# A change to a kernel

A Trainium2 kernel in Tile. Each change is traced through the code before it is run; then its result is given, and at the end why.

## The inputs

From the reference program:

~~~python
D_MODEL = 1024
BATCH = 1
SEQ = 1024
DEPTH = 1
HEAD_DIM = 64
N_Q_HEADS = 8
N_KV_HEADS = 2
GROUP = N_Q_HEADS // N_KV_HEADS
ATTN_WIDTH = N_Q_HEADS * HEAD_DIM
KV_WIDTH = N_KV_HEADS * HEAD_DIM
WINDOW = 128
BLOCK = 128
ROT_DIM = HEAD_DIM // 4
ROPE_THETA = 500000.0
CONV_WIDTH = D_MODEL - ATTN_WIDTH
CONV_K = 3
PROJ_WIDTH = ATTN_WIDTH + 2 * KV_WIDTH + 3 * CONV_WIDTH
MIX_WIDTH = ATTN_WIDTH + CONV_WIDTH
N_KEYS = 128
N_EXPERTS = N_KEYS * N_KEYS
PEER_HEADS = 8
PEER_QDIM = 256
PEER_HALF = PEER_QDIM // 2
PEER_TOPK = 16
PEER_CHUNK = 128
DN_ALPHA = (2.0 * DEPTH) ** 0.25
DN_BETA = (8.0 * DEPTH) ** -0.25
LN_EPS = 1e-5
kernel_name = "hymba_swa_sink_shortconv_peer_deepnorm"
_drawn_inputs = setup_inputs
def setup_inputs(seed: int = 0) -> dict:
    key = jax.random.key(seed)
    ks = jax.random.split(key, 20)
    f32 = jnp.float32
    nrm = lambda k, shape, scale: jax.random.normal(k, shape, f32) * scale
    x = jax.random.normal(ks[0], (BATCH, SEQ, D_MODEL), f32)
    offs = jax.random.randint(ks[1], (BATCH, 1), 0, 1024, dtype=jnp.int32)
    positions = (jnp.arange(SEQ, dtype=jnp.int32)[None, :] + offs).astype(jnp.int32)
    return {
        "x": x,
        "positions": positions,
        "w_in": nrm(ks[2], (DEPTH, D_MODEL, PROJ_WIDTH), D_MODEL ** -0.5),
        "b_in": nrm(ks[3], (DEPTH, PROJ_WIDTH), 0.02),
        "attn_sinks": nrm(ks[4], (DEPTH, N_Q_HEADS), 0.5),
        "conv_w": nrm(ks[5], (DEPTH, CONV_K, CONV_WIDTH), CONV_K ** -0.5),
        "w_out": nrm(ks[6], (DEPTH, MIX_WIDTH, D_MODEL), MIX_WIDTH ** -0.5 * DN_BETA),
        "b_out": nrm(ks[7], (DEPTH, D_MODEL), 0.02),
        "ln1_g": 1.0 + nrm(ks[8], (DEPTH, D_MODEL), 0.02),
        "ln1_b": nrm(ks[9], (DEPTH, D_MODEL), 0.02),
        "w_pq": nrm(ks[10], (DEPTH, D_MODEL, PEER_HEADS * PEER_QDIM), D_MODEL ** -0.5),
        "sub_keys1": nrm(ks[11], (DEPTH, N_KEYS, PEER_HALF), PEER_HALF ** -0.5),
        "sub_keys2": nrm(ks[12], (DEPTH, N_KEYS, PEER_HALF), PEER_HALF ** -0.5),
        "u_experts": nrm(ks[13], (DEPTH, N_EXPERTS, D_MODEL), D_MODEL ** -0.5),
        "v_experts": nrm(ks[14], (DEPTH, N_EXPERTS, D_MODEL), (PEER_HEADS * PEER_TOPK) ** -0.5 * DN_BETA),
        "ln2_g": 1.0 + nrm(ks[15], (DEPTH, D_MODEL), 0.02),
        "ln2_b": nrm(ks[16], (DEPTH, D_MODEL), 0.02),
    }
def setup_inputs(seed=0):
    import zlib
    import numpy as np
    out = dict(_drawn_inputs(seed))
    spreads = {}
    factors = {'b_in': 4.243,
     'attn_sinks': 8.0,
     'b_out': 3.563,
     'ln1_g': 2.957,
     'ln1_b': 2.812,
     'sub_keys1': 2.698,
     'sub_keys2': 2.703,
     'u_experts': 2.924,
     'ln2_g': 2.865,
     'ln2_b': 2.858}
    for name, (base, spread) in spreads.items():
        noise = np.random.default_rng([zlib.crc32(name.encode()), seed]).standard_normal(out[name].shape)
        drawn = base * np.exp(spread * noise) if base else spread * noise
        out[name] = __import__('jax').numpy.asarray(drawn.astype(out[name].dtype))
    for name, factor in factors.items():
        out[name] = (out[name] * factor).astype(out[name].dtype)
    return out
~~~

## The kernel

This version passes the check below.

~~~python
import math
from contextlib import ExitStack
import numpy as np
import concourse.bacc as bacc
import concourse.bass as bass
import concourse.tile as tile
from concourse import mybir
from concourse.bass_utils import run_bass_kernel_spmd
from concourse.masks import make_identity
from concourse._compat import with_exitstack
F32 = mybir.dt.float32
F32R = mybir.dt.float32r
F16 = mybir.dt.float16
BF16 = mybir.dt.bfloat16
I32 = mybir.dt.int32
U32 = mybir.dt.uint32
AF = mybir.ActivationFunctionType
ALU = mybir.AluOpType
AX = mybir.AxisListType
PS = bass.MemoryType.PSUM
DR = bass.MemoryType.DRAM
P = 128
T = 1024
D = 1024
NJ = D // P
NB = T // P
HD = 64
NQH = 8
NH = 8
TOPK = 16
ROT = 16
ALPHA = 2.0 ** 0.25
EPS = 1e-5
NEG = -1.0e30
LOW = -3.0e38
MAGIC = 12582912.0
INV_FREQ = [float(np.float32(500000.0 ** (-i / ROT))) for i in range(0, ROT, 2)]
GROUPS = [[0, 1], [2, 3], [4, 5], [6, 7]]
DENSE = [0, 1, 2, 3, 4]
ROWS = [5, 6, 7]
D0 = DENSE[0]
ND = len(DENSE)
TD = ND * P
HALVES = [256, TD - 256] if TD > 512 else [TD]
NMAX = max(len(g) for g in GROUPS) * P
NC = 128
QUAD = 4
TG = 32
OT = 8
HB = 64
GSCALE = 2.0 ** 15
NGATHER = 4
TK = 6
ORDER = (0, 1)
AHEAD = 8
NW = 5
WIDTH = [TOPK // (a + 1) for a in range(TOPK)]
START = [sum(WIDTH[:a]) for a in range(TOPK)]
NCAND = sum(WIDTH)
def _pieces(value, bits, count):
    out = []
    for i in range(count - 1):
        m, e = math.frexp(value)
        p = math.ldexp(math.floor(m * 2 ** bits), e - bits)
        out.append(p)
        value -= p
    out.append(float(np.float32(value)))
    return out
@with_exitstack
def block_kernel(ctx: ExitStack, tc: tile.TileContext, d, out):
    nc = tc.nc
    act = nc.scalar.activation
    V = nc.vector
    G = nc.gpsimd
    const = ctx.enter_context(tc.tile_pool(name="const", bufs=1))
    dram = ctx.enter_context(tc.tile_pool(name="dram", bufs=1, space=DR))
    keep = ctx.enter_context(tc.tile_pool(name="keep", bufs=1))
    h1d = dram.tile([NB, P, D], F32, name="h1d")
    hTd = dram.tile([2, P, NJ, TD], F32, name="hTd")
    gd = dram.tile([TD // TG, P, NC, TG], F32, name="gd")
    ident = const.tile([P, P], F32, name="ident")
    make_identity(nc, ident)
    idx, gw, e12 = {}, {}, {}
    def layer_norm(o, src, par, small, sums=None):
        s = small.tile([P, 8], F32, name="lnst", bufs=2)
        junk = small.tile([P, D], F16, name="junk")
        if sums is None:
            act(junk, src, AF.Copy, accum_out=s[:, 0:1])
        else:
            V.tensor_reduce(s[:, 0:1], sums, axis=AX.X, op=ALU.add)
        V.tensor_scalar(s[:, 1:2], s[:, 0:1], -1.0 / D, None, op0=ALU.mult)
        act(junk, src, AF.Square, bias=s[:, 1:2], accum_out=s[:, 2:3])
        V.tensor_scalar(s[:, 3:4], s[:, 2:3], 1.0 / D, EPS, op0=ALU.mult, op1=ALU.add)
        act(s[:, 4:5], s[:, 3:4], AF.Sqrt)
        V.reciprocal(s[:, 5:6], s[:, 4:5])
        V.tensor_tensor(s[:, 6:7], s[:, 5:6], s[:, 5:6], op=ALU.mult)
        V.tensor_tensor(s[:, 6:7], s[:, 6:7], s[:, 3:4], op=ALU.mult)
        V.tensor_scalar(s[:, 6:7], s[:, 6:7], -0.5, 1.5, op0=ALU.mult, op1=ALU.add)
        V.tensor_tensor(s[:, 5:6], s[:, 5:6], s[:, 6:7], op=ALU.mult)
        V.scalar_tensor_tensor(o, src, s[:, 1:2], par[0], op0=ALU.add, op1=ALU.mult)
        V.scalar_tensor_tensor(o, o, s[:, 5:6], par[1], op0=ALU.mult, op1=ALU.add)
    def split(dh, dl, src, eng=nc.vector):
        act(dh, src, AF.Copy)
        eng.tensor_tensor(dl, src, dh.bitcast(F32), op=ALU.subtract)
    ln2d = d["lnp"].rearrange("(o a) e -> o a e", o=1)
    tk = ctx.enter_context(tc.tile_pool(name="tk", bufs=1))
    with ExitStack() as s1:
        p1 = s1.enter_context(tc.tile_pool(name="p1", bufs=1))
        gb = s1.enter_context(tc.tile_pool(name="gb", bufs=1))
        p2 = s1.enter_context(tc.tile_pool(name="p2", bufs=1))
        pk = s1.enter_context(tc.tile_pool(name="pk", bufs=2, space=PS))
        pm = s1.enter_context(tc.tile_pool(name="pm", bufs=2, space=PS))
        pt = s1.enter_context(tc.tile_pool(name="pt", bufs=2, space=PS))
        bias = p1.tile([P, 26], F32, name="bias")
        nc.sync.dma_start(bias, d["bias"])
        def topk16(vals, inds, src, scr, n):
            V.max(vals[:, 0:8], src)
            V.max_index(inds[:, 0:8], vals[:, 0:8], src)
            V.match_replace(scr[:, :n], vals[:, 0:8], src, LOW)
            V.max(vals[:, 8:16], scr[:, :n])
            V.max_index(inds[:, 8:16], vals[:, 8:16], scr[:, :n])
        def tree(m, o):
            V.tensor_tensor(m[:, :, 0:8], m[:, :, 0:8], m[:, :, 8:16], op=ALU.add)
            V.tensor_tensor(m[:, :, 0:4], m[:, :, 0:4], m[:, :, 4:8], op=ALU.add)
            V.tensor_tensor(m[:, :, 0:2], m[:, :, 0:2], m[:, :, 2:4], op=ALU.add)
            V.tensor_tensor(o, m[:, :, 0], m[:, :, 1], op=ALU.add)
        def gates_of_all(tb, e1, e2, g):
            f3 = gb.tile([P, 3, P], F32, name="f3")
            ei = gb.tile([P, P], I32, name="ei")
            V.tensor_copy(f3[:, 0], e1.rearrange("p h k -> p (h k)"))
            V.tensor_copy(ei, e2.rearrange("p h k -> p (h k)"))
            V.tensor_scalar(ei, ei, 7, None, op0=ALU.bitwise_and)
            V.tensor_copy(f3[:, 2], ei)
            V.tensor_tensor(f3[:, 1], e2.rearrange("p h k -> p (h k)"), f3[:, 2], op=ALU.subtract)
            tp = pk.tile([P, 4, P], F32, name="pk")
            for i in range(3):
                nc.tensor.transpose(tp[:, i], f3[:, i], ident)
            nc.tensor.transpose(tp[:, 3], g.rearrange("p h k -> p (h k)"), ident)
            iT = gb.tile([P, 5, P], F16, name="iT", bufs=2)
            act(iT[:, 0:3], tp[:, 0:3], AF.Copy)
            act(iT[:, 3], tp[:, 3], AF.Copy, scale=GSCALE)
            V.scalar_tensor_tensor(iT[:, 4], tp[:, 3], GSCALE, iT[:, 3], op0=ALU.mult, op1=ALU.subtract)
            def wide(o, i, n, step, t0):
                wshp = [P, n, HB // OT, OT]
                V.tensor_tensor(o.rearrange("p n (a t) -> p n a t", t=OT),
                                iT[:, i, t0:t0 + HB].rearrange("p (a t) -> p a t", t=OT)[:, None].to_broadcast(wshp),
                                keys[:, 0:n * step:step, None, :].to_broadcast(wshp), op=ALU.is_equal)
            shp = [P, P, OT]
            for t0 in range(0, P, TG):
                if t0 % HB == 0:
                    da = gb.tile([P, 16, HB], F16, name="da")
                    wide(da, 1, 16, 8, t0)
                    db = gb.tile([P, 3, 8, HB], F16, name="db")
                    wide(db[:, 0], 2, 8, 1, t0)
                    for i in (1, 2):
                        V.tensor_tensor(db[:, i], db[:, 0], iT[:, 2 + i, None, t0:t0 + HB].to_broadcast([P, 8, HB]),
                                        op=ALU.mult)
                st = [gb.tile([P, NC // 2, TG], F32, name="st", bufs=3) for _ in range(2)]
                for t1 in range(t0, t0 + TG, OT):
                    ts = slice(t1, t1 + OT)
                    td = slice(t1 % HB, t1 % HB + OT)
                    def mk(name):
                        return tk.tile(shp, F16, name=name, tag="dec", bufs=4)
                    o1, oh, ol = mk("o1"), mk("oh"), mk("ol")
                    V.tensor_tensor(o1, iT[:, 0, None, ts].to_broadcast(shp), keys, op=ALU.is_equal)
                    for o, i in ((oh, 1), (ol, 2)):
                        V.tensor_tensor(o.rearrange("p (a b) t -> p a b t", b=8),
                                        da[:, :, None, td].to_broadcast([P, 16, 8, OT]),
                                        db[:, i, None, :, td].to_broadcast([P, 16, 8, OT]), op=ALU.mult)
                    for t2 in range(0, OT, 4):
                        ps = pk.tile([P, 4, P], F32, name="pk")
                        for t in range(4):
                            nc.tensor.matmul(ps[:, t], oh[:, :, t2 + t], o1[:, :, t2 + t], start=True, stop=False)
                            nc.tensor.matmul(ps[:, t], ol[:, :, t2 + t], o1[:, :, t2 + t], start=False, stop=True)
                        tt = t1 - t0 + t2
                        for z in range(2):
                            act(st[z][:, :, tt:tt + 4].rearrange("p n t -> p t n"),
                                ps[:, :, z * 64:(z + 1) * 64], AF.Copy, scale=1.0 / GSCALE)
                    yield
                for z in range(2):
                    nc.sync.dma_start(gd[((tb - D0) * P + t0) // TG, :, z * 64:(z + 1) * 64], st[z])
        def product_keys(tb, v16, i16):
            cand = tk.tile([P, NH, NCAND], F32, name="cand")
            for a in range(8):
                w = WIDTH[a]
                V.tensor_tensor(cand[:, :, START[a]:START[a] + w], v16[:, 1, :, 0:w],
                                v16[:, 0, :, a:a + 1].to_broadcast([P, NH, w]), op=ALU.add)
            V.tensor_tensor(cand[:, :, START[8]:], v16[:, 0, :, 8:16],
                            v16[:, 1, :, 0:1].to_broadcast([P, NH, 8]), op=ALU.add)
            sc = tk.tile([P, NH, TOPK], F32, name="sc")
            pi = tk.tile([P, NH, TOPK], U32, name="pi")
            scr = tk.tile([P, P], F32, name="scr2", bufs=2)
            for h in range(NH):
                topk16(sc[:, h], pi[:, h], cand[:, h], scr, NCAND)
                if h % 2:
                    yield
            g = (keep if tb in ROWS else tk).tile([P, NH, TOPK], F32, name=f"g{tb}" if tb in ROWS else "g")
            V.tensor_tensor(g, sc, sc[:, :, 0:1].to_broadcast([P, NH, TOPK]), op=ALU.subtract)
            act(g, g, AF.Exp)
            gs = tk.tile([P, NH], F32, name="gs")
            V.tensor_reduce(gs, g, axis=AX.X, op=ALU.add)
            V.reciprocal(gs, gs)
            V.tensor_tensor(g, g, gs[:, :, None].to_broadcast([P, NH, TOPK]), op=ALU.mult)
            pf = tk.tile([P, NH, TOPK], F16, name="pf")
            V.tensor_copy(pf, pi)
            fi = tk.tile([P, 2, NH, TOPK], F16, name="fi")
            V.tensor_copy(fi, i16)
            df = tk.tile([P, 2, NH, TOPK], F16, name="df")
            V.tensor_copy(df[:, :, :, 0:1], fi[:, :, :, 0:1])
            V.tensor_tensor(df[:, :, :, 1:], fi[:, :, :, 1:], fi[:, :, :, :-1], op=ALU.subtract)
            e1 = tk.tile([P, NH, TOPK], F16, name="e1")
            e2 = tk.tile([P, NH, TOPK], F16, name="e2")
            HH = NH // 2
            for q in range(2):
                hs = slice(q * HH, (q + 1) * HH)
                shp = [P, HH, TOPK, TOPK]
                def mk(name):
                    return tk.tile(shp, F16, name=name, tag="dec", bufs=4)
                x1, x2 = mk("x1"), mk("x2")
                act(x1, df[:, 0, hs, :, None].to_broadcast(shp), AF.Copy)
                act(x2, df[:, 1, hs, :, None].to_broadcast(shp), AF.Copy)
                ge = mk("ge")
                V.tensor_tensor(ge, pf[:, hs, None, :].to_broadcast(shp), thr[:, None].to_broadcast(shp), op=ALU.is_ge)
                V.tensor_tensor(x1, x1, ge, op=ALU.mult)
                tree(x1, e1[:, hs])
                yield
                V.tensor_tensor(ge, ge, dst[:, None].to_broadcast(shp), op=ALU.mult)
                b = tk.tile([P, HH, TOPK], F16, name="b")
                tree(ge, b)
                V.tensor_tensor(b, pf[:, hs], b, op=ALU.subtract)
                yield
                g2 = mk("g2")
                V.tensor_tensor(g2, b[:, :, None, :].to_broadcast(shp), rnk[:, None].to_broadcast(shp), op=ALU.is_ge)
                V.tensor_tensor(x2, x2, g2, op=ALU.mult)
                tree(x2, e2[:, hs])
                yield
            e12[tb] = (e1, e2)
            gw[tb] = g
            if tb in ROWS:
                ef = tk.tile([P, NH, TOPK], F32, name="ef")
                V.scalar_tensor_tensor(ef, e1, 128.0, e2, op0=ALU.mult, op1=ALU.add)
                ix = keep.tile([P, NH * TOPK], I32, name=f"ix{tb}")
                V.tensor_copy(ix, ef.rearrange("p h k -> p (h k)"))
                idx[tb] = ix
            else:
                yield from gates_of_all(tb, e1, e2, g)
        NM = NMAX
        kT = p1.tile([P, 2, P + NM], F32, name="kT")
        utail = p1.tile([P, 4, 2], F32, name="utail")
        V.memset(utail, 0.0)
        vprev = None
        best = {}
        side = iter(())
        loads = []
        def weights(c):
            raw = p2.tile([P, NJ, P], F32, name="raw", tag="raw", bufs=3)
            loads.append(nc.sync.dma_start(raw, d["wall"][c]))
            wh = p2.tile([P, NJ, P], F32R, name="wh", bufs=2)
            wl = p2.tile([P, NJ, P], F32R, name="wl", bufs=2)
            split(wh, wl, raw, G)
            return wh, wl
        def project(c, mov, n, w=None):
            wh, wl = w or weights(c)
            ps = pm.tile([P, 512], F32, name="mm")
            mh, ml = mov
            for j in range(NJ):
                for i, (w, m) in enumerate(((wh, mh), (wh, ml), (wl, mh))):
                    nc.tensor.matmul(ps[:, :n], w[:, j], m[:, j, :n], start=(j == 0 and i == 0),
                                     stop=(j == NJ - 1 and i == 2))
            next(side, None)
            if c % 3:
                for _ in range(1):
                    next(side, None)
            return ps
        def spans(gi):
            blocks = GROUPS[gi]
            return blocks, len(blocks), len(blocks) * P, blocks[0] * P
        def rows_in(gi):
            blocks, nb, n, t0 = spans(gi)
            first = weights(0)
            xh = p2.tile([P, NJ, NM], F32R, name="xh", tag="T", bufs=4)
            xl = p2.tile([P, NJ, NM], F32R, name="xl", tag="T", bufs=4)
            for j in range(0, NJ, 2):
                raw = p2.tile([P, 2, NM], F32, name="rawx", tag="raw", bufs=3)
                nc.sync.dma_start(raw[:, :, :n], d["xT"][:, j:j + 2, t0:t0 + n])
                split(xh[:, j:j + 2, :n], xl[:, j:j + 2, :n], raw[:, :, :n])
            qkv = p1.tile([P, nb, 768], F32, name="qkv", tag="qkv")
            for c in range(6):
                ps = project(c, (xh, xl), n, None if c else first)
                cT = p2.tile([P, NM], F32, name="cT", bufs=2)
                act(cT[:, :n], ps[:, :n], AF.Identity, bias=bias[:, c:c + 1])
                tp = pt.tile([P, 4, P], F32, name="tp")
                for b in range(nb):
                    nc.tensor.transpose(tp[:, b], cT[:, b * P:(b + 1) * P], ident)
                act(qkv[:, :, c * P:(c + 1) * P], tp[:, :nb], AF.Copy)
            return xh, xl, qkv
        def scores(gi, b, qkv):
            tb = GROUPS[gi][b]
            if b == 0 and gi:
                last = P * len(GROUPS[gi - 1])
                V.tensor_copy(kT[:, :, 0:P], kT[:, :, last:last + P])
            qk = qkv[:, b, 0:640].rearrange("p (h e) -> p h e", e=HD)
            ra = p1.tile([P, 10, ROT], F32, name="ra", bufs=2)
            rb = p1.tile([P, 10, ROT], F32, name="rb", bufs=2)
            V.tensor_tensor(ra, qk[:, :, 0:ROT], cs[:, tb:tb + 1].to_broadcast([P, 10, ROT]), op=ALU.mult)
            V.tensor_tensor(rb, qk[:, :, 0:ROT], sn[:, tb:tb + 1].to_broadcast([P, 10, ROT]), op=ALU.mult)
            V.tensor_tensor(qk[:, :, 0:8], ra[:, :, 0:8], rb[:, :, 8:16], op=ALU.subtract)
            V.tensor_tensor(qk[:, :, 8:16], ra[:, :, 8:16], rb[:, :, 0:8], op=ALU.add)
            kd = p1.tile([P, 2, 2, HD], F32, name="kd", bufs=2)
            V.tensor_copy(kd, qk[:, 8:10, None].to_broadcast([P, 2, 2, HD]))
            vn = p1.tile([P, P], F32, name="vn", bufs=3)
            V.tensor_copy(vn, qkv[:, b, 640:768])
            tp = pt.tile([P, 4, P], F32, name="tp")
            for c in range(4):
                nc.tensor.transpose(tp[:, c], qkv[:, b, c * P:(c + 1) * P], ident)
            qT = p1.tile([P, 4, P], F32, name="qT")
            act(qT, tp, AF.Copy, scale=HD ** -0.5)
            tp = pt.tile([P, 4, P], F32, name="tp")
            for c in range(2):
                nc.tensor.transpose(tp[:, c], kd[:, c].rearrange("p a e -> p (a e)"), ident)
            act(kT[:, :, (b + 1) * P:(b + 2) * P], tp[:, 0:2], AF.Copy)
            first = tb == 0
            k0 = P if first else 0
            nk = 2 * P - k0
            nm = p1.tile([P, NQH], F32, name="nm", bufs=2)
            den = p1.tile([P, NQH], F32, name="den", bufs=2)
            S = []
            for hp in range(2):
                s = p1.tile([P, 4, nk], F32, name="S", tag="t4k", bufs=TK)
                sp = [pm.tile([P, 2, 256], F32, name=f"sp{z}", tag="sp", bufs=2) for z in range(2)]
                for z in range(2):
                    nc.tensor.matmul(sp[z][:, :, :nk], identb, maskb[:, None, k0:].to_broadcast([P, 2, nk]),
                                     start=True, stop=False)
                for hh in range(2):
                    pr = 2 * hp + hh
                    for z in range(2):
                        zs = slice(z * HD, (z + 1) * HD)
                        nc.tensor.matmul(sp[z][:, hh, :nk], qT[zs, pr], kT[zs, pr // 2, b * P + k0:(b + 2) * P],
                                         start=False, stop=(hh == 1))
                h0 = 4 * hp
                for z in range(2):
                    V.tensor_reduce(nm[:, h0 + z:h0 + 4:2], sp[z][:, :, :nk], axis=AX.X, op=ALU.max, negate=True)
                V.tensor_tensor(nm[:, h0:h0 + 4], nm[:, h0:h0 + 4], nsinks[:, h0:h0 + 4], op=ALU.min)
                for z in range(2):
                    for hh in range(2):
                        h4 = 2 * hh + z
                        act(s[:, h4], sp[z][:, hh, :nk], AF.Exp, bias=nm[:, h0 + h4:h0 + h4 + 1],
                            accum_out=den[:, h0 + h4:h0 + h4 + 1])
                S.append(s)
            se = p1.tile([P, NQH], F32, name="se", bufs=2)
            V.tensor_tensor(se, sinks, nm, op=ALU.add)
            act(se, se, AF.Exp)
            V.tensor_tensor(den, den, se, op=ALU.add)
            V.reciprocal(den, den)
            return S, den, vn, k0, nk
        def values(b, y, S, den, vn, k0, nk):
            nonlocal vprev
            yh, yl = y
            po = pm.tile([P, NQH, HD], F32, name="po", tag="sp", bufs=2)
            for hp in range(2):
                pT = p1.tile([P, 4, nk], F32, name="pT", tag="t4k", bufs=TK)
                for hh in range(2):
                    tp = pt.tile([P, 2, nk], F32, name="tp")
                    for z in range(2):
                        for kk in range(0, nk, P):
                            nc.tensor.transpose(tp[:, z, kk:kk + P], S[hp][:, 2 * hh + z, kk:kk + P], ident)
                    act(pT[:, 2 * hh:2 * hh + 2], tp, AF.Copy)
                for h4 in range(4):
                    h = 4 * hp + h4
                    vs = slice((h // 4) * HD, (h // 4 + 1) * HD)
                    for kk in range(0, nk, P):
                        vt = vn if kk == nk - P else vprev
                        nc.tensor.matmul(po[:, h], pT[:, h4, kk:kk + P], vt[:, vs],
                                         start=(kk == 0), stop=(kk == nk - P))
            vprev = vn
            ya = p1.tile([P, NQH, HD], F32, name="ya")
            V.tensor_tensor(ya, po, den[:, :, None].to_broadcast([P, NQH, HD]), op=ALU.mult)
            tp = pt.tile([P, 4, P], F32, name="tp")
            for c in range(4):
                nc.tensor.transpose(tp[:, c], ya[:, 2 * c:2 * c + 2].rearrange("p a e -> p (a e)"), ident)
            split(yh[:, 0:4, b * P:(b + 1) * P], yl[:, 0:4, b * P:(b + 1) * P], tp)
        def conv(gi, c, x, y):
            blocks, nb, n, t0 = spans(gi)
            xh, xl = x
            yh, yl = y
            pc = project(10 + c, (xh, xl), n)
            gc = p2.tile([P, NM], F32, name="cT", bufs=2)
            act(gc[:, :n], pc[:, :n], AF.Identity, bias=bias[:, 10 + c:11 + c])
            px = project(14 + c, (xh, xl), n)
            u = p1.tile([P, NM + 2], F32, name="u")
            V.tensor_copy(u[:, 0:2], utail[:, c])
            V.scalar_tensor_tensor(u[:, 2:n + 2], px[:, :n], bias[:, 14 + c:15 + c], gc[:, :n],
                                   op0=ALU.add, op1=ALU.mult)
            V.tensor_copy(utail[:, c], u[:, n:n + 2])
            cv = p1.tile([P, NM], F32, name="cv")
            act(cv[:, :n], u[:, 0:n], AF.Copy, scale=convw[:, c, 0:1])
            for t in (1, 2):
                V.scalar_tensor_tensor(cv[:, :n], u[:, t:t + n], convw[:, c, t:t + 1], cv[:, :n],
                                       op0=ALU.mult, op1=ALU.add)
            pg = project(6 + c, (xh, xl), n)
            V.scalar_tensor_tensor(cv[:, :n], pg[:, :n], bias[:, 6 + c:7 + c], cv[:, :n],
                                   op0=ALU.add, op1=ALU.mult)
            split(yh[:, 4 + c, :n], yl[:, 4 + c, :n], cv[:, :n])
        def mixed(gi, y):
            blocks, nb, n, t0 = spans(gi)
            yh, yl = y
            r = p1.tile([P, nb, D], F32, name="r", tag="r")
            rsum = p1.tile([P, nb, 8], F32, name="rsum", bufs=2)
            with tc.issue_after(loads[-1].ins):
                nc.sync.dma_start(r, d["x"][t0:t0 + n].rearrange("(b p) e -> p b e", p=P))
            for c in range(8):
                ps = project(18 + c, (yh, yl), n)
                mT = p2.tile([P, NM], F32, name="cT", bufs=2)
                act(mT[:, :n], ps[:, :n], AF.Identity, bias=bias[:, 18 + c:19 + c])
                tp = pt.tile([P, 4, P], F32, name="tp")
                for b in range(nb):
                    nc.tensor.transpose(tp[:, b], mT[:, b * P:(b + 1) * P], ident)
                for b in range(nb):
                    rc = r[:, b, c * P:(c + 1) * P]
                    V.scalar_tensor_tensor(rc, rc, ALPHA, tp[:, b], op0=ALU.mult, op1=ALU.add,
                                           accum_out=rsum[:, b, c:c + 1])
            return r, rsum
        def normed(gi, r, rsum):
            blocks, nb, n, t0 = spans(gi)
            hh_ = p2.tile([P, NJ, NM], F32R, name="hh", tag="T", bufs=4)
            hl_ = p2.tile([P, NJ, NM], F32R, name="hl", tag="T", bufs=4)
            for b, tb in enumerate(blocks):
                layer_norm(r[:, b], r[:, b], (ln1[:, 0], ln1[:, 1]), p1, rsum[:, b])
                nc.sync.dma_start(h1d[tb], r[:, b])
                for q in range(2):
                    tp = pt.tile([P, 4, P], F32, name="tp")
                    for j in range(4):
                        nc.tensor.transpose(tp[:, j], r[:, b, (4 * q + j) * P:(4 * q + j + 1) * P], ident)
                    split(hh_[:, 4 * q:4 * q + 4, b * P:(b + 1) * P], hl_[:, 4 * q:4 * q + 4, b * P:(b + 1) * P], tp)
            lo, hi = [f(t for t in blocks if t in DENSE) if any(t in DENSE for t in blocks) else None
                      for f in (min, max)]
            if lo is not None:
                dsl = slice((lo - D0) * P, (hi + 1 - D0) * P)
                ssl = slice((lo - blocks[0]) * P, (hi + 1 - blocks[0]) * P)
                nc.sync.dma_start(hTd[0, :, :, dsl], hh_[:, :, ssl].bitcast(F32))
                nc.sync.dma_start(hTd[1, :, :, dsl], hl_[:, :, ssl].bitcast(F32))
            return hh_, hl_
        def keys_of(gi, h):
            blocks, nb, n, t0 = spans(gi)
            hh_, hl_ = h
            v16 = [tk.tile([P, 2, NH, TOPK], F32, name="v16", bufs=4) for b in range(nb)]
            i16 = [tk.tile([P, 2, NH, TOPK], U32, name="i16", bufs=4) for b in range(nb)]
            for c in range(16):
                ps = project(26 + c, (hh_, hl_), n)
                qq = p2.tile([P, NM], F32, name="cT", bufs=2)
                act(qq[:, :n], ps[:, :n], AF.Copy)
                sp = pt.tile([P, 4, P], F32, name="tp")
                for b in range(nb):
                    nc.tensor.matmul(sp[:, b], qq[:, b * P:(b + 1) * P], skT[:, c % 2], start=True, stop=True)
                for b in range(nb):
                    scr = tk.tile([P, P], F32, name="scr", bufs=2)
                    topk16(v16[b][:, c % 2, c // 2], i16[b][:, c % 2, c // 2], sp[:, b], scr, P)
            for b, tb in enumerate(blocks):
                best[tb] = (v16[b], i16[b])
        def chosen(gi):
            for tb in sorted(GROUPS[gi], key=lambda t: t in ROWS):
                yield from product_keys(tb, *best[tb])
        xin = rows_in(0)
        skT = const.tile([P, 2, P], F32, name="skT")
        nc.sync.dma_start(skT, d["skT"].rearrange("s p n -> p s n"))
        mask = p1.tile([P, 2 * P], F32, name="mask")
        G.memset(mask, 0.0)
        G.affine_select(out=mask, in_=mask, pattern=[[1, 2 * P]], compare_op=ALU.is_gt, fill=NEG,
                        base=0, channel_multiplier=-1)
        G.affine_select(out=mask, in_=mask, pattern=[[-1, 2 * P]], compare_op=ALU.is_ge, fill=NEG,
                        base=P, channel_multiplier=1)
        maskb = p1.tile([P, 2 * P], BF16, name="maskb")
        G.tensor_copy(maskb, mask)
        identb = p1.tile([P, P], BF16, name="identb")
        G.tensor_copy(identb, ident)
        convw = p1.tile([P, 4, 3], F32, name="convw")
        nc.sync.dma_start(convw, d["convw"])
        sinks = p1.tile([P, NQH], F32, name="sinks")
        nc.sync.dma_start(sinks, d["sinks"].to_broadcast([P, NQH]))
        nsinks = p1.tile([P, NQH], F32, name="nsinks")
        V.tensor_scalar(nsinks, sinks, -1.0, None, op0=ALU.mult)
        ln1 = p1.tile([P, 2, D], F32, name="ln1")
        nc.gpsimd.dma_start(ln1, d["lnp"].rearrange("(o a) e -> o a e", o=1)[:, 0:2].to_broadcast([P, 2, D]))
        thr = tk.tile([P, TOPK, TOPK], F16, name="thr")
        dst = tk.tile([P, TOPK, TOPK], F16, name="dst")
        rnk = tk.tile([P, TOPK, TOPK], F16, name="rnk")
        for r in range(TOPK):
            G.memset(thr[:, r], float(START[r]) if r else -1.0)
            G.memset(dst[:, r], float(START[r] - START[r - 1]) if r else 0.0)
            G.memset(rnk[:, r], float(r) if r else -1.0)
        keys = gb.tile([P, P, OT], F16, name="keys")
        G.iota(keys, pattern=[[1, P], [0, OT]], base=0, channel_multiplier=0,
               allow_small_or_imprecise_dtypes=True)
        cs = p1.tile([P, NB, ROT], F32, name="cs")
        sn = p1.tile([P, NB, ROT], F32, name="sn")
        posi = p1.tile([P, NB], I32, name="posi")
        nc.sync.dma_start(posi, d["pos"])
        posf = p1.tile([P, NB], F32, name="posf")
        V.tensor_copy(posf, posi)
        ang = p1.tile([P, NB, 8], F32, name="ang")
        for i, f in enumerate(INV_FREQ):
            V.tensor_scalar(ang[:, :, i], posf, f, None, op0=ALU.mult)
        n = p1.tile([P, NB, 8], F32, name="n")
        for scale, bits, count in ((4096.0, 7, 4), (1.0, 11, 3)):
            full = 2.0 * math.pi * scale
            V.tensor_scalar(n, ang, float(np.float32(1.0 / full)), MAGIC, op0=ALU.mult, op1=ALU.add)
            V.tensor_scalar(n, n, MAGIC, None, op0=ALU.subtract)
            for c in _pieces(full, bits, count):
                V.scalar_tensor_tensor(ang, n, -c, ang, op0=ALU.mult, op1=ALU.add)
        lim = float(np.nextafter(np.float32(math.pi), np.float32(0)))
        V.tensor_scalar(ang, ang, lim, -lim, op0=ALU.min, op1=ALU.max)
        act(sn[:, :, 0:8], ang, AF.Sin)
        V.tensor_scalar(n, ang, float(np.float32(math.pi / 2)), float(np.float32(2 * math.pi)),
                        op0=ALU.is_gt, op1=ALU.mult)
        V.tensor_scalar(ang, ang, float(np.float32(math.pi / 2)), None, op0=ALU.add)
        V.tensor_tensor(ang, ang, n, op=ALU.subtract)
        V.tensor_scalar(ang, ang, lim, -lim, op0=ALU.min, op1=ALU.max)
        act(cs[:, :, 0:8], ang, AF.Sin)
        V.tensor_copy(sn[:, :, 8:16], sn[:, :, 0:8])
        V.tensor_copy(cs[:, :, 8:16], cs[:, :, 0:8])
        for gi, blocks in enumerate(GROUPS):
            xh, xl, qkv = xin
            y = [p2.tile([P, NJ, NM], F32R, name=f"y{z}", tag="T", bufs=4) for z in range(2)]
            a = [scores(gi, 0, qkv)]
            for c in range(4):
                conv(gi, c, (xh, xl), y)
                if c + 1 < len(blocks):
                    a.append(scores(gi, c + 1, qkv))
                if c and c <= len(blocks):
                    values(c - 1, y, *a[c - 1])
            r, rsum = mixed(gi, y)
            if gi + 1 < len(GROUPS):
                xin = rows_in(gi + 1)
            h = normed(gi, r, rsum)
            keys_of(gi, h)
            for _ in side:
                pass
            side = chosen(gi)
    with ExitStack() as s2:
        gp = s2.enter_context(tc.tile_pool(name="gp", bufs=1, reuse_waits="tile"))
        pd = s2.enter_context(tc.tile_pool(name="pd", bufs=6, space=PS, reuse_waits="tile"))
        pg = s2.enter_context(tc.tile_pool(name="pg", bufs=1, space=PS, reuse_waits="tile"))
        dh = s2.enter_context(tc.tile_pool(name="dh", bufs=1, reuse_waits="tile"))
        dn = s2.enter_context(tc.tile_pool(name="dn", bufs=1, reuse_waits="tile"))
        lens = HALVES
        offs = [sum(lens[:i]) for i in range(len(lens))]
        hT = [dh.tile([P, NJ, TD], F32R, name=f"hT{z}") for z in range(2)]
        for j in range(NJ):
            for z in range(2):
                with tc.issue_after(loads[j - NJ].ins), tc.high_priority():
                    nc.sync.dma_start(hT[z][:, j].bitcast(F32), hTd[z, :, j])
        accT = None
        def second_norm(tb, src):
            par = []
            for i in (2, 3):
                p = gp.tile([P, D], F32, name="ln2", tag="t4k", bufs=NGATHER)
                G.dma_start(p, ln2d[:, i:i + 1].to_broadcast([P, 1, D]).rearrange("p a e -> p (a e)"))
                par.append(p)
            o = gp.tile([P, D], F32, name="o", tag="t4k", bufs=NGATHER)
            layer_norm(o, src, par, gp)
            G.dma_start(out[tb * P:(tb + 1) * P], o)
        W = {}
        gq = {}
        def up(c):
            q = c // QUAD
            raw = dn.tile([P, NJ, P], F32, name="uraw", tag="raw", bufs=4)
            nc.sync.dma_start(raw, d["uT"][c])
            uh = dn.tile([P, NJ, P], F32R, name="uh", tag="uh", bufs=2)
            ul = dn.tile([P, NJ, P], F32R, name="ul", tag="ul", bufs=2)
            split(uh, ul, raw)
            ps = [pd.tile([P, 512], F32, name="pd") for _ in lens]
            for j in range(NJ):
                for k, (w, z) in enumerate(((uh, 0), (uh, 1), (ul, 0))):
                    for i, n in enumerate(lens):
                        nc.tensor.matmul(ps[i][:, :n], w[:, j], hT[z][:, j, offs[i]:offs[i] + n], start=(j == 0 and k == 0),
                                         stop=(j == NJ - 1 and k == 2))
            if q not in gq:
                gq[q] = dn.tile([P, TD // TG, QUAD, TG], F32, name="gq", bufs=2)
                nc.sync.dma_start(gq[q], gd[:, :, q * QUAD:(q + 1) * QUAD].rearrange("a p c t -> p a c t"))
            ge = dn.tile([P, TD], F32, name="ge", bufs=2)
            for i, n in enumerate(lens):
                act(ge[:, offs[i]:offs[i] + n], ps[i][:, :n], AF.Gelu)
            V.tensor_tensor(ge.rearrange("p (a t) -> p a t", t=TG), ge.rearrange("p (a t) -> p a t", t=TG),
                            gq[q][:, :, c % QUAD], op=ALU.mult)
            wh = dn.tile([P, TD], F32R, name="Wh", bufs=NW)
            wl = dn.tile([P, TD], F32R, name="Wl", bufs=NW)
            split(wh, wl, ge)
            W[c] = (wh, wl)
        def values_of(q, jj, tags=("vh", "vl")):
            raw = dn.tile([P, 2, QUAD, P], F32, name="vraw", tag="raw", bufs=4)
            nc.sync.dma_start(raw, d["vL"][q, jj])
            vh = dn.tile([P, 2, QUAD, P], F32R, name="vh", tag=tags[0], bufs=2)
            vl = dn.tile([P, 2, QUAD, P], F32R, name="vl", tag=tags[1], bufs=2)
            split(vh, vl, raw, G if jj < 2 else V)
            return vh, vl
        def add(q, j, v, halves):
            nonlocal accT
            if accT is None:
                accT = dn.tile([P, NJ, TD], F32, name="accT")
            vh, vl = v
            ps = {i: pd.tile([P, 512], F32, name="pd") for i in halves}
            for k in range(QUAD):
                wh, wl = W[q * QUAD + k]
                for p, (vv, w) in enumerate(((vh, wh), (vh, wl), (vl, wh))):
                    for i in halves:
                        n = lens[i]
                        nc.tensor.matmul(ps[i][:, :n], vv[:, j % 2, k], w[:, offs[i]:offs[i] + n],
                                         start=(k == 0 and p == 0), stop=(k == QUAD - 1 and p == 2))
            for i in halves:
                n = lens[i]
                o = accT[:, j, offs[i]:offs[i] + n]
                if q == 0:
                    act(o, ps[i][:, :n], AF.Copy)
                else:
                    V.tensor_tensor(o, o, ps[i][:, :n], op=ALU.add)
        def down(q, jj):
            v = values_of(q, jj)
            for j in (2 * jj, 2 * jj + 1):
                add(q, j, v, range(len(lens)))
        def finish(b):
            h1 = dn.tile([P, D], F32, name="h1f", tag="raw", bufs=4)
            nc.sync.dma_start(h1, h1d[DENSE[b]])
            sums = gp.tile([P, 2], F32, name="sums", bufs=2)
            for z in range(2):
                tp = pd.tile([P, 4, P], F32, name="pd")
                for j in range(4):
                    nc.tensor.transpose(tp[:, j], accT[:, 4 * z + j, b * P:(b + 1) * P], ident)
                hz = h1[:, z * 512:(z + 1) * 512]
                V.scalar_tensor_tensor(hz, hz, ALPHA, tp.rearrange("p a e -> p (a e)"), op0=ALU.mult, op1=ALU.add,
                                       accum_out=sums[:, z:z + 1])
            layer_norm(h1, h1, par, gp, sums)
            nc.sync.dma_start(out[DENSE[b] * P:(DENSE[b] + 1) * P], h1)
        def gathered(tb):
            g = gw[tb].rearrange("p h k -> p (h k)")
            h1 = gp.tile([P, D], F32, name="h1", tag="t4k", bufs=NGATHER)
            G.dma_start(h1, h1d[tb])
            h1p = pg.tile([P, D], F32, name="pg")
            act(h1p, h1, AF.Copy)
            a = gp.tile([P, P], F32, name="a", bufs=2)
            for k in range(P):
                row = gp.tile([P, D], F32, name="row", tag="t4k", bufs=NGATHER)
                G.indirect_dma_start(out=row, out_offset=None, in_=d["u"],
                                     in_offset=bass.IndirectOffsetOnAxis(ap=idx[tb][:, k:k + 1], axis=0))
                V.scalar_tensor_tensor(row, row, 1.0, h1p, op0=ALU.mult, op1=ALU.mult, accum_out=a[:, k:k + 1])
                yield
            act(a, a, AF.Gelu)
            V.tensor_tensor(a, a, g, op=ALU.mult)
            acc = pg.tile([P, D], F32, name="pg")
            h1 = gp.tile([P, D], F32, name="h1", tag="t4k", bufs=NGATHER)
            G.dma_start(h1, h1d[tb])
            act(acc, h1, AF.Copy, scale=ALPHA)
            for k in range(P):
                row = gp.tile([P, D], F32, name="row", tag="t4k", bufs=NGATHER)
                G.indirect_dma_start(out=row, out_offset=None, in_=d["v"],
                                     in_offset=bass.IndirectOffsetOnAxis(ap=idx[tb][:, k:k + 1], axis=0))
                V.scalar_tensor_tensor(acc, row, a[:, k:k + 1], acc, op0=ALU.mult, op1=ALU.add)
                yield
            second_norm(tb, acc)
        def all_gathered():
            for tb in ROWS:
                yield from gathered(tb)
        steps = all_gathered()
        total = 2 * P * len(ROWS)
        units = NC + NC // QUAD * 4
        done = 0
        def advance(u):
            nonlocal done
            while done < min(total, AHEAD + (total - AHEAD) * u * 10 // (9 * units)):
                next(steps, None)
                done += 1
        unit = 0
        last = NC // QUAD - 1
        for q in range(last + 1):
            seq = [(up, q * QUAD)]
            if q:
                seq += [(down, q - 1, jj) for jj in range(4)]
            seq += [(up, q * QUAD + i) for i in range(1, QUAD)]
            for f, *args in seq:
                f(*args)
                next(side, None)
                unit += 1
                advance(unit)
        vs = [values_of(last, jj, ("vh", "vl") if jj < 2 else ("uh", "ul")) for jj in range(4)]
        for _ in steps:
            pass
        par = []
        for i in (2, 3):
            p = gp.tile([P, D], F32, name="ln2", tag="t4k", bufs=NGATHER)
            nc.sync.dma_start(p, ln2d[:, i:i + 1].to_broadcast([P, 1, D]).rearrange("p a e -> p (a e)"))
            par.append(p)
        for i in ORDER:
            for j in range(NJ):
                add(last, j, vs[j // 2], [i])
            for b in range(offs[i] // P, (offs[i] + lens[i]) // P):
                finish(b)
def lay_out(i):
    def m(name):
        return np.asarray(i[name])
    f = np.ascontiguousarray
    x = m("x")[0]
    w = np.concatenate([m("w_in")[0], m("w_out")[0], m("w_pq")[0]], axis=1)
    nch = w.shape[1] // P
    return {
        "x": f(x),
        "xT": f(x.T.reshape(NJ, P, T).transpose(1, 0, 2)),
        "pos": f(m("positions")[0].reshape(NB, P).T),
        "wall": f(w.reshape(NJ, P, nch, P).transpose(2, 1, 0, 3)),
        "bias": f(np.concatenate([m("b_in")[0], m("b_out")[0]]).reshape(26, P).T),
        "sinks": f(m("attn_sinks")),
        "convw": f(m("conv_w")[0].reshape(3, 4, P).transpose(2, 1, 0)),
        "lnp": f(np.stack([m("ln1_g")[0], m("ln1_b")[0], m("ln2_g")[0], m("ln2_b")[0]])),
        "skT": f(np.stack([m("sub_keys1")[0].T, m("sub_keys2")[0].T])),
        "u": f(m("u_experts")[0]),
        "v": f(m("v_experts")[0]),
        "uT": f(m("u_experts")[0].reshape(NC, P, NJ, P).transpose(0, 3, 2, 1)),
        "vL": f(m("v_experts")[0].reshape(NC // QUAD, QUAD, P, NJ // 2, 2, P).transpose(0, 3, 2, 4, 1, 5)),
    }
def kernel(**inputs):
    nc = bacc.Bacc("TRN2", target_bir_lowering=False, num_devices=1)
    arrays = {f"in_{k}": a for k, a in lay_out(inputs).items()}
    d = {k[3:]: nc.dram_tensor(k, a.shape, mybir.dt.from_np(a.dtype), kind="ExternalInput").ap()
         for k, a in arrays.items()}
    out = nc.dram_tensor("out_0_dram", (T, D), F32, kind="ExternalOutput").ap()
    with tile.TileContext(nc, schedule_with_timeline_sim=True) as tc:
        block_kernel(tc, d, out)
    r = run_bass_kernel_spmd(nc, [arrays], core_ids=[0])
    return r.results[0]["out_0_dram"].reshape(1, T, D)
~~~

## The check

Each version is built for the chip and then run in the instruction-level simulator with its race detector on. The run must end, and the outputs must be finite and agree with the reference within bounds. A version can fail by a data race, a semaphore race, a deadlock, NaN or inf, wrong values, a read of memory that it has not written, or a refusal by the build. The simulator fills memory that was never written with NaN and refuses most reads of bytes that still belong to an earlier tile. Tile gives a tile its slot at its first write; tiles of one tag take their slots in the order in which the code first writes them, while other ready work may be reordered; a deadlock over slots is found when the kernel is built.

## Change 1, to the kernel above

~~~diff
--- before.py
+++ after.py
@@ -35,7 +35,7 @@
 LOW = -3.0e38
 MAGIC = 12582912.0
 INV_FREQ = [float(np.float32(500000.0 ** (-i / ROT))) for i in range(0, ROT, 2)]
-GROUPS = [[0, 1], [2, 3], [4, 5], [6, 7]]
+GROUPS = [[0, 1], [2, 3, 4], [5, 6, 7]]
 DENSE = [0, 1, 2, 3, 4]
 ROWS = [5, 6, 7]
 D0 = DENSE[0]
@@ -50,7 +50,7 @@
 HB = 64
 GSCALE = 2.0 ** 15
 NGATHER = 4
-TK = 6
+TK = 5
 ORDER = (0, 1)
 AHEAD = 8
 NW = 5
@@ -155,7 +155,7 @@
                     for i in (1, 2):
                         V.tensor_tensor(db[:, i], db[:, 0], iT[:, 2 + i, None, t0:t0 + HB].to_broadcast([P, 8, HB]),
                                         op=ALU.mult)
-                st = [gb.tile([P, NC // 2, TG], F32, name="st", bufs=3) for _ in range(2)]
+                st = [gb.tile([P, NC // 4, TG], F32, name="st", bufs=4) for _ in range(4)]
                 for t1 in range(t0, t0 + TG, OT):
                     ts = slice(t1, t1 + OT)
                     td = slice(t1 % HB, t1 % HB + OT)
@@ -173,12 +173,12 @@
                             nc.tensor.matmul(ps[:, t], oh[:, :, t2 + t], o1[:, :, t2 + t], start=True, stop=False)
                             nc.tensor.matmul(ps[:, t], ol[:, :, t2 + t], o1[:, :, t2 + t], start=False, stop=True)
                         tt = t1 - t0 + t2
-                        for z in range(2):
+                        for z in range(4):
                             act(st[z][:, :, tt:tt + 4].rearrange("p n t -> p t n"),
-                                ps[:, :, z * 64:(z + 1) * 64], AF.Copy, scale=1.0 / GSCALE)
+                                ps[:, :, z * 32:(z + 1) * 32], AF.Copy, scale=1.0 / GSCALE)
                     yield
-                for z in range(2):
-                    nc.sync.dma_start(gd[((tb - D0) * P + t0) // TG, :, z * 64:(z + 1) * 64], st[z])
+                for z in range(4):
+                    nc.sync.dma_start(gd[((tb - D0) * P + t0) // TG, :, z * 32:(z + 1) * 32], st[z])
         def product_keys(tb, v16, i16):
             cand = tk.tile([P, NH, NCAND], F32, name="cand")
             for a in range(8):
@@ -269,7 +269,7 @@
                                      stop=(j == NJ - 1 and i == 2))
             next(side, None)
             if c % 3:
-                for _ in range(1):
+                for _ in range(2):
                     next(side, None)
             return ps
         def spans(gi):
@@ -308,7 +308,7 @@
             V.tensor_tensor(qk[:, :, 8:16], ra[:, :, 8:16], rb[:, :, 0:8], op=ALU.add)
             kd = p1.tile([P, 2, 2, HD], F32, name="kd", bufs=2)
             V.tensor_copy(kd, qk[:, 8:10, None].to_broadcast([P, 2, 2, HD]))
-            vn = p1.tile([P, P], F32, name="vn", bufs=3)
+            vn = p1.tile([P, P], F32, name="vn", bufs=4)
             V.tensor_copy(vn, qkv[:, b, 640:768])
             tp = pt.tile([P, 4, P], F32, name="tp")
             for c in range(4):
@@ -322,8 +322,8 @@
             first = tb == 0
             k0 = P if first else 0
             nk = 2 * P - k0
-            nm = p1.tile([P, NQH], F32, name="nm", bufs=2)
-            den = p1.tile([P, NQH], F32, name="den", bufs=2)
+            nm = p1.tile([P, NQH], F32, name="nm", bufs=3)
+            den = p1.tile([P, NQH], F32, name="den", bufs=3)
             S = []
             for hp in range(2):
                 s = p1.tile([P, 4, nk], F32, name="S", tag="t4k", bufs=TK)
@@ -463,7 +463,7 @@
         xin = rows_in(0)
         skT = const.tile([P, 2, P], F32, name="skT")
         nc.sync.dma_start(skT, d["skT"].rearrange("s p n -> p s n"))
-        mask = p1.tile([P, 2 * P], F32, name="mask")
+        mask = p1.tile([P, 2 * P], F32, name="mask", tag="t4k", bufs=TK)
         G.memset(mask, 0.0)
         G.affine_select(out=mask, in_=mask, pattern=[[1, 2 * P]], compare_op=ALU.is_gt, fill=NEG,
                         base=0, channel_multiplier=-1)
@@ -532,9 +532,9 @@
             if gi + 1 < len(GROUPS):
                 xin = rows_in(gi + 1)
             h = normed(gi, r, rsum)
-            keys_of(gi, h)
             for _ in side:
                 pass
+            keys_of(gi, h)
             side = chosen(gi)
     with ExitStack() as s2:
         gp = s2.enter_context(tc.tile_pool(name="gp", bufs=1, reuse_waits="tile"))
@@ -658,6 +658,8 @@
             second_norm(tb, acc)
         def all_gathered():
             for tb in ROWS:
+                while tb not in gw:
+                    next(side)
                 yield from gathered(tb)
         steps = all_gathered()
         total = 2 * P * len(ROWS)
~~~

### Trace

1. The diff, hunk by hunk.
 - `GROUPS` becomes [0,1], [2,3,4], [5,6,7]. NMAX goes 256 to 384, which widens `xh/xl/y/hh/hl` (tag "T"), `kT`, `cT`, `u`, `cv`, `qkv`, `r`.
 - `TK` goes 6 to 5: slots of tag "t4k" in p1, shared by `S` and `pT`.
 - `st`: four tiles of [P,32,32] with bufs=4, plus the ACT copies and DMAs that match.
 - `project`: two extra `next(side, None)` instead of one when `c % 3`.
 - `vn` bufs 3 to 4; `nm` and `den` bufs 2 to 3.
 - `mask` moves into tag "t4k".
 - `for _ in side` is drained before `keys_of`.
 - `all_gathered` drives `side` until `tb in gw`.

2. Widths. With n=384, `ps[:, :n]` lies inside [P,512], one bank. `tp[:, b]` with b up to 2 lies inside 4 columns of 128. `kT` has P+384=512 columns; block b=2 writes 384:512. The carry for group 1 is `last = 256`, reading 256:384; for group 2 it is 384, reading 384:512. Both are inside. `cT[:, b*P:(b+1)*P]` ends at 384. Closed.

3. `st`. For z=0..3, `ps[:, :, z*32:(z+1)*32]` covers 0:128, the DMA writes the same columns of `gd`, and each tile is [P,32,32]. All four tiles are written before the four DMAs; bufs=4 holds exactly four. The next TG step's first write waits for the previous DMA, which depends on nothing later. Closed.

4. Space in s1, bytes per partition.
 - const 512+1024 = 1536. keep: three `g` and three `ix` at 512 = 3072.
 - tk: dec 8192, cand (NCAND=50) 1600, sc+pi 1024, scr2 1024, g 512, gs 32, pf 256, fi+df 1024, e1+e2 512, b 128, ef 512, v16+i16 8192, scr 1024, thr/dst/rnk 1536: 25568.
 - gb: f3 1536, ei 512, iT 2560, keys 2048, da 2048, db 3072, st 16384: 28160.
 - p1: qkv 9216, ra+rb 2560, kd 2048, vn 2048, qT 2048, kT 4096, t4k 5×4096=20480, ya 2048, u 1544, cv 1536, r 12288, junk 2048, ln1 8192, maskb+identb 768, cs+sn 1024, ang+n 512, and small ones (bias 104, utail 32, nm+den 192, se 64, rsum 192, lnst 64, convw 48, sinks pair 64, pos pair 64) 824: 73280.
 - p2: raw 12288, wh+wl 16384, T 4×12288=49152, cT 3072: 80896.
 - Total 212512. The Trainium skill's SBUF page leaves about 208 KiB = 212992 after the DMA scratch. Rounding bias, u and convw up to 32 bytes adds 64, giving 212576. It fits, so the build has room, narrowly.

5. `vn`, `nm`, `den`. In group 1 at c=1 the live `vn` are `vprev` (block 1) and blocks 2, 3, 4: four, with bufs=4. `den` has three live with bufs=3. Closed.

6. `v16` and `i16`, bufs=4. Group 0 takes two. `keys_of(1)` takes three, so a slot of group 0 must free. Does its reader come first? The drain `for _ in side` now precedes `keys_of(gi, h)`, so group 0's `product_keys` readers are emitted before it. Group 2 after group 1 is the same, with three. Closed.

7. `all_gathered`. At s2 `side` is `chosen(2)` over blocks 5, 6, 7, all in ROWS. `gw[tb]` is set after the last yield and `idx[tb]` follows with no yield between, so when the while loop ends `idx[tb]` exists. No path reaches `gates_of_all`, so the closed pools `gb` and `pk` are not touched; `tk` and `keep` are still open. `next(side, None)` after each unit only moves it further. Closed.

8. `mask` in t4k. It is written by memset and two affine_selects, read by `G.tensor_copy(maskb, mask)`, and never read later. Its slot frees without help from anything behind it. Closed.

9. "t4k" with TK=5. Group 0, two blocks: S of blocks 0 and 1 are four tiles. values(0) runs at c=1, with `pT` as the fifth; it and its successor can proceed because `S[0]` of block 0 is released after its transposes. Fine.

10. Group 1, three blocks. `a = [scores(gi, 0, qkv)]` takes two S: A0, A1. At c=0, `c + 1 < len(blocks)` gives scores(1): B0, B1. At c=1, 2<3, so scores(2) comes before `values(c - 1, ...)`: C0, C1. Thus six S precede the first `pT` in first-write order, with five slots. Does C1 ever get one? It needs A0 released, whose readers are the transposes of values(0), hp=0: hh=0 and hh=1, two heads each, all four heads.

11. Can those transposes run early? They need only A0 and two "tp" slots. The pool is `pt`, bufs=2, and the two `tp` of scores(2) are evacuated to `qT` and `kT` with no t4k tile. So both values(0) tiles, tp1 and tp2, can be filled by reordered PE work. A0 is then released and C1 gets its slot. The suspicion at C1 alone closes.

12. The next tile of the tag is `pT` of hp=0. The five slots now hold A1, B0, B1, C0, C1. `act(pT[:, 2*hh:2*hh+2], tp, AF.Copy)` is its first write. Which could free?
 - A1 is read by values(0), hp=1, through tp3 and tp4. tp3 needs tp1's slot. tp1 is freed only by the copy into `pT`, the blocked instruction.
 - B0 and B1 are read in values(1), C0 and C1 in values(2), through still later `tp` tiles of the same two-slot tag.
 The cycle is: pT waits for A1; A1 waits for tp3; tp3 waits for tp1; tp1 waits for pT.

13. Could pt have more slots? PSUM use is pk 2, mm 2, sp 2, pt 2: eight banks, and `bufs=2` is explicit. Could another tag carry the transposes? No, `tp = pt.tile([P, 2, nk], F32, name="tp")` is the only target. Reordering cannot help, since first writes within a tag follow code order. With six slots, pT would take A0's place beside six S and the chain would move; with five it does not.

14. Weighing. The space total in step 4 is tight but fits, and shapes, keys and the gathered path close. The slot cycle of step 12 arises in group 1 on every schedule, at the first `pT` after three blocks' scores, and is found while the build allocates slots, before anything runs. Forecast: deadlock over tag "t4k" against `tp`.

Verdict before the run: it deadlocks (chance of passing: 5 in 100).

### Result

The version deadlocked.

~~~text
DeadlockException: Deadlock detected!
Tile tp_3162 (needed by I-3163, InstMatmult from kernel.py::366) is waiting for a slot of tag 'tp' (without tag= or offset=, a tile's tag is its name) of pool 'pt' (bufs=2); all of that tag's slots are held by tp_3141, tp_3147.
Tile pT_3140 (needed by I-3146, InstActivation from kernel.py::367) is waiting for a slot of tag 't4k' of pool 'p1' (bufs=5); all of that tag's slots are held by S_2513, S_2757, S_2773, S_3102, S_3118.
Tile wh_4097 (needed by I-4099, InstActivation from kernel.py::103) is waiting for a slot of tag 'wh' (without tag= or offset=, a tile's tag is its name) of pool 'p2' (bufs=2); all of that tag's slots are held by wh_3963, wh_4013.
Tile raw_4369 (needed by I-4370, InstDMACopy from kernel.py::257) is waiting for a slot of tag 'raw' (without tag= or offset=, a tile's tag is its name) of pool 'p2' (bufs=3); all of that tag's slots are held by raw_4095, raw_4160, raw_4207.
Tile u_6633 (needed by I-6634, InstTensorCopy from kernel.py::391) is waiting for a slot of tag 'u' (without tag= or offset=, a tile's tag is its name) of pool 'p1' (bufs=1); all of that tag's slots are held by u_6377.
If the tiles on a line above must be live at the same time, raise bufs= for their tag or give some of them another tag.
  line 726, in kernel: with tile.TileContext(nc, schedule_with_timeline_sim=True) as tc:
~~~

## Trying a fix

Step 12 already found the fault. The message has `pT_3140` waiting on tag 't4k' (bufs=5), held by S_2513, S_2757, S_2773, S_3102 and S_3118, which are step 12's A1, B0, B1, C0 and C1. `tp_3162` waits behind tp_3141 and tp_3147. A repair must emit values(0) before scores(2).

~~~diff
--- before.py
+++ after.py
@@ -525,8 +525,8 @@
             for c in range(4):
                 conv(gi, c, (xh, xl), y)
+                if c and c <= len(blocks):
+                    values(c - 1, y, *a[c - 1])
                 if c + 1 < len(blocks):
                     a.append(scores(gi, c + 1, qkv))
-                if c and c <= len(blocks):
-                    values(c - 1, y, *a[c - 1])
             r, rsum = mixed(gi, y)
             if gi + 1 < len(GROUPS):
~~~

At most four `S` tiles now precede the next `pT`, so five slots suffice: the first `pT` takes the fifth, and the second takes that of the fully transposed `S`. `vprev` still advances in block order. `po` now falls between the `sp` tiles of two blocks, but `ya` frees it. No bytes are added; the total of 212576 against about 208 KiB stays tight. The main risks are that total and a later fault hidden by the deadlock. Chance of passing: 84 in 100.

The patched version passed the check.

The run confirms that the patched order builds and meets the bounds with `TK = 5` and groups of three; the patched version was not run on a chip. The patch cures the fault for the check and keeps every hunk, though no run tested one alone. It gives up placing the third block's scores before `values(0)`. "must emit values(0) before scores(2)" is too strong: six slots, with room found elsewhere, would also break this cycle.

## Why change 1 failed

The rule is the one stated with the check: tiles of one tag are first written in code order. A tile that waits for a slot therefore needs an earlier holder whose last readers can run without it. Before the change, groups of two put at most four `S` tiles before the next `pT`, and tag `t4k` had six slots, so a slot was still free for it.

On a chip. The build stops while the instructions are being ordered, so no program exists and nothing reaches a chip.

The trace in hindsight. The outcome was reached by the right cause, and steps 10 to 12 decided it. The byte total in step 4 recounts to 212512. One remark in step 13 is off: with six slots, `pT` taking the first `S` tile's place would stand beside five `S`, not six; the conclusion that the chain would then move holds. Step 1 puts the growth of `qkv` and `r` down to NMAX, but both are sized by `nb`; the bytes that step 4 counts for them are right. The patched version keeps the same tiles and `TK`, so its pass settles that the narrow space of step 4 fits the build. It also keeps the `v16` order and the `gw` loop, and passed with them.

To carry over. When a change enlarges a loop's group or cuts a tag's slots, count in code order how many tiles of that tag are first written before the first one that drains them. Then check, for each tile that must wait, whether some holder can be freed without it. Here the first `S` tile could be, but freeing the oldest one that still held a slot needed a second small tag that only the blocked tile's writer empties.
